# A change to a kernel

A Trainium2 kernel in raw Bass. Each change is traced through the code before it is run; then its result is given, and at the end why.

## The inputs

From the reference program:

~~~python
D_MODEL = 1024
BATCH = 1
SEQ = 512
DEPTH = 1
CHUNK = 64
RWKV_HEADS = 16
RWKV_HEAD_DIM = 64
RWKV_DIM = RWKV_HEADS * RWKV_HEAD_DIM
DECAY_LORA = 64
ICL_LORA = 64
GATE_LORA = 128
RWKV_COLS = 3 * RWKV_DIM + DECAY_LORA + ICL_LORA + GATE_LORA
RWKV_SPLITS = (RWKV_DIM, 2 * RWKV_DIM, 3 * RWKV_DIM, 3 * RWKV_DIM + DECAY_LORA, 3 * RWKV_DIM + DECAY_LORA + ICL_LORA)
GN_EPS = 64e-5
ATT_HQ = 16
ATT_HKV = 4
ATT_GROUP = ATT_HQ // ATT_HKV
ATT_DH = 64
WINDOW = 128
WINDOW_CHUNKS = WINDOW // CHUNK
Q_COLS = ATT_HQ * ATT_DH
KV_COLS = ATT_HKV * ATT_DH
QKV_COLS = Q_COLS + 2 * KV_COLS
N_BRANCH = 2
GATE_COLS = N_BRANCH * D_MODEL
IN_COLS = RWKV_COLS + QKV_COLS + GATE_COLS
D_FF = 2816
CONV_WIDTH = 3
RMS_EPS = 1e-6
NEG_INF = -1e30
kernel_name = 'hybrid_rwkv7_swa_sink_convffn'
_drawn_inputs = setup_inputs
def setup_inputs(seed: int = 0) -> dict:
    key = jax.random.key(seed)
    ks = jax.random.split(key, 32)
    f32 = jnp.float32
    L = DEPTH
    def nrm(k, shape, scale):
        return jax.random.normal(k, shape, f32) * scale
    return {
        'x': nrm(ks[0], (BATCH, SEQ, D_MODEL), 1.0),
        'norm1_g': 1.0 + nrm(ks[1], (L, D_MODEL), 0.05),
        'w_in': nrm(ks[2], (L, D_MODEL, IN_COLS), D_MODEL ** -0.5),
        'rwkv_mu': jax.random.uniform(ks[3], (L, RWKV_COLS), f32),
        'w0': jax.random.uniform(ks[4], (L, RWKV_DIM), f32, -6.0, 0.0),
        'w2': nrm(ks[5], (L, DECAY_LORA, RWKV_DIM), 0.1),
        'a0': nrm(ks[6], (L, RWKV_DIM), 0.5),
        'a2': nrm(ks[7], (L, ICL_LORA, RWKV_DIM), ICL_LORA ** -0.5),
        'g2': nrm(ks[8], (L, GATE_LORA, RWKV_DIM), GATE_LORA ** -0.5),
        'k_k': 0.85 + nrm(ks[9], (L, RWKV_DIM), 0.05),
        'k_a': 1.0 + nrm(ks[10], (L, RWKV_DIM), 0.05),
        'r_k': nrm(ks[11], (L, RWKV_HEADS, RWKV_HEAD_DIM), 0.1),
        'lnx_w': 1.0 + nrm(ks[12], (L, RWKV_DIM), 0.05),
        'lnx_b': nrm(ks[13], (L, RWKV_DIM), 0.02),
        'b_qkv': nrm(ks[14], (L, QKV_COLS), 0.02),
        'attn_sink': nrm(ks[15], (L, ATT_HQ), 1.0),
        'gate_b': nrm(ks[16], (L, GATE_COLS), 0.1),
        'w_proj_a': nrm(ks[17], (L, RWKV_DIM, D_MODEL), RWKV_DIM ** -0.5),
        'w_proj_b': nrm(ks[18], (L, Q_COLS, D_MODEL), Q_COLS ** -0.5),
        'w_out': nrm(ks[19], (L, D_MODEL, D_MODEL), D_MODEL ** -0.5),
        'norm2_g': 1.0 + nrm(ks[20], (L, D_MODEL), 0.05),
        'w_up': nrm(ks[21], (L, D_MODEL, 2 * D_FF), D_MODEL ** -0.5),
        'conv_w': nrm(ks[22], (L, CONV_WIDTH, 2 * D_FF), CONV_WIDTH ** -0.5),
        'conv_b': nrm(ks[23], (L, 2 * D_FF), 0.02),
        'w_down': nrm(ks[24], (L, D_FF, D_MODEL), D_FF ** -0.5),
        'normf_g': 1.0 + nrm(ks[25], (D_MODEL,), 0.05),
    }
def setup_inputs(seed=0):
    import zlib
    import numpy as np
    out = dict(_drawn_inputs(seed))
    spreads = {}
    factors = {'w2': 4.484,
     'k_k': 4.216,
     'k_a': 3.26,
     'lnx_w': 3.757,
     'lnx_b': 8.0,
     'b_qkv': 4.393,
     'attn_sink': 8.0,
     'gate_b': 4.425,
     'conv_b': 4.033}
    for name, (base, spread) in spreads.items():
        noise = np.random.default_rng([zlib.crc32(name.encode()), seed]).standard_normal(out[name].shape)
        drawn = base * np.exp(spread * noise) if base else spread * noise
        out[name] = __import__('jax').numpy.asarray(drawn.astype(out[name].dtype))
    for name, factor in factors.items():
        out[name] = (out[name] * factor).astype(out[name].dtype)
    return out
~~~

## The kernel

This version passes the check below. Parts that the changes do not touch are left out, as marked.

~~~python
from contextlib import ExitStack, contextmanager
import numpy as np
import concourse.bass as bass
from concourse import mybir
F32 = mybir.dt.float32
F32R = mybir.dt.float32r
F16 = mybir.dt.float16
U32 = mybir.dt.uint32
ALU = mybir.AluOpType
ACT = mybir.ActivationFunctionType
AX = mybir.AxisListType.X
P = 128
T = 512
D = 1024
KT = D // P
NT = T // P
C = 128
HD = 64
PAIRS = 8
DFF = 2816
FT = DFF // P
RW = 3328
QKV = 1536
AC = 64
LEVELS = 7
# ... lines 26 to 31 stand in the diff
N_AUX, N_QKV, N_RKV, N_GATE, N_PROJ, N_OUT, N_UP = 0, 2, 14, 38, 54, 70, 78
# ... lines 33 to 40 stand in the diff
                  ("cw0", 2 * FT), ("cw1", 2 * FT), ("cw2", 2 * FT), ("cb", 2 * FT)):
    PARAMS[_name] = (N_PAR, _n)
    N_PAR += _n
PAR_ROWS = (126, 88, 88)
class Chain:
    def __init__(self, eng, sem):
        self.eng, self.sem, self.base, self.k = eng, sem, 0, 0
# ... lines 48 to 59 left out
def build(nc, x, norm1_g, w_in, rwkv_mu, w0, w2, a0, a2, g2, k_k, k_a, r_k, lnx_w, lnx_b,
          b_qkv, attn_sink, gate_b, w_proj_a, w_proj_b, w_out, norm2_g, w_up, conv_w,
          conv_b, w_down, normf_g, out):
    with ExitStack() as ctx:
        def sb(name, shape, dt=F32):
            return ctx.enter_context(nc.sbuf_tensor(name, shape, dt))
        def sem(name):
            return ctx.enter_context(nc.semaphore(name))
        ident = sb("ident", [P, P])
# ... lines 69 to 83 left out
        eps_col = sb("eps_col", [P, 2])
# ... lines 85 to 89 left out
        raw = sb("raw", [P, RAW, KT, P])
        whi = sb("whi", [P, HL, KT, P], F32R)
        wlo = sb("wlo", [P, HL, KT, P], F32R)
        stat = sb("stat", [P, 16])
# ... lines 94 to 98 left out
        K = 1024
        def size(shape, dt):
            return (int(np.prod(shape[1:])) * (2 if dt == F16 else 4) + 31) // 32 * 32
        def at(off, name, shape, dt=F32):
            assert off + size(shape, dt) <= arena_bytes, name
            return nc.alloc_sbuf_tensor_at(name, shape, dt, offset=base + off)
# ... lines 105 to 112 left out
        XHL, ZR, QR, KVR = 0, 32 * K, 80 * K, 96 * K
# ... lines 114 to 175 left out
        mh = at(ZR, "mh", [P, KT, T], F32R)
        ml = at(QR, "ml", [P, KT, T], F32R)
        gl = at(PREP, "gl", [P, 2, 2, T])
        gs = at(PREP + 12 * K + 32, "gs", [P, 2, 2, T])
        ta = at(KVR + 8 * K, "ta", [P, 2, T])
        xblk = at(KVR + 12 * K, "xblk", [P, 2, NT, P])
        hh = at(ZR, "hh", [P, FT, T], F32R)
        hl = at(ZR + 2 * K * FT, "hl", [P, FT, T], F32R)
        X1 = ZR + 4 * K * FT
        x1 = at(X1, "x1", [P, KT, T])
# ... lines 186 to 199 stand in the diff
        loaded = [sem(f"loaded{b}") for b in range(RAW)]
        w_hi = sem("w_hi")
        w_lo = sem("w_lo")
        slot_done = sem("slot_done")
        ps_free = sem("ps_free")
# ... lines 205 to 216 left out
        x_sq = sem("x_sq")
        x_inv = sem("x_inv")
# ... lines 219 to 294 left out
        ml_ready = sem("ml_ready")
        xblk_in = [sem(f"xblk_in{b}") for b in range(2)]
        sq1_ready = sem("sq1_ready")
        res_ps = sem("res_ps")
# ... lines 299 to 305 left out
        xnh_ready = sem("xnh_ready")
        xnl_ready = sem("xnl_ready")
        silu_ready = sem("silu_ready")
        h_ready = sem("h_ready")
# ... lines 310 to 326 stand in the diff
        w_q_v = w_in[0, :, RW:RW + D].rearrange("(k p) (h t c) -> h p k t c", p=P, h=2, c=HD)
        w_k_v = w_in[0, :, RW + D:RW + QKV].rearrange("(k p) (b h t c) -> b h p k t c", p=P, b=2,
                                                      h=2, c=HD)
        x_v = x[0].rearrange("(j p) c -> p j c", p=P)
        out_v = out[0].rearrange("(j p) c -> p j c", p=P)
        def flat(ap):
            return ap.rearrange("p a b -> p (a b)")
# ... lines 334 to 337 left out
        def load_values(n, b):
            return (n - b) * 8 + 32
        block = ctx.enter_context(nc.Block())
        @block.sync
        def _(sp):
            def load(n, b, pieces, reuse=True):
                if reuse:
                    sp.wait_ge(w_lo, n - 3)
                for dst, src in pieces:
                    sp.dma_start(dst, src).then_inc(loaded[b], 16)
            def by_k(b, src, kn=KT):
                h = kn // 2
                return [(raw[:, b, 0:h, :], src[:, 0:h]), (raw[:, b, h:kn, :], src[:, h:kn])]
            def by_col(b, lo, hi):
                return [(raw[:, b, :, 0:HD], lo), (raw[:, b, :, HD:P], hi)]
            for j in range(NT):
                sp.dma_start(xt[:, j, :], x_v[:, j, :]).then_inc(x_in[j], 16)
# ... lines 355 to 360 left out
            for h in range(2):
                dst = rows[:, 0, h * HD:(h + 1) * HD]
                sp.dma_start(dst[o:o + 8], bqv[h]).then_inc(rows_in, 16)
                sp.dma_start(dst[o + 8:o + 10], bkv[0][h]).then_inc(rows_in, 16)
                sp.dma_start(dst[o + 10:o + 12], bkv[1][h]).then_inc(rows_in, 16)
# ... lines 366 to 382 left out
            with sp.Fori(0, 4) as i:
                for u in range(4):
                    b = (2 + u) % RAW
                    cols = bass.ts(i * 2 + u // 2, P)
                    if u % 2:
                        pieces = by_k(b, w_pa_v[:, :, cols])
                    else:
                        pieces = [(raw[0:HD, b], w_pb_v[0][:, :, cols]),
                                  (raw[HD:P, b], w_pb_v[1][:, :, cols])]
                    load(i * 4 + N_PROJ + u, b, pieces)
            with sp.Fori(0, 2) as i:
                for u in range(4):
                    b = (2 + u) % RAW
                    load(i * 4 + N_OUT + u, b, by_k(b, w_out_v[:, :, bass.ts(i * 4 + u, P)]))
            with sp.Fori(0, FT // 2) as i:
                for u in range(4):
# ... lines 399 to 416 stand in the diff
            chain = Chain(pool, pool_chain)
            def diagonal(t, value):
                chain(pool.memset(t[:, :], 0.0))
                chain(pool.affine_select(out=t[:, :], in_=t[:, :], compare_op=ALU.not_equal,
                                         fill=value, base=0, pattern=[[-1, P]],
                                         channel_multiplier=1))
            diagonal(ident, 1.0)
            pool.wait_ge(pool_chain, chain.k)
            pool.memset(eps_col[:, 0:1], 1e-6).then_inc(consts, 1)
            for name, src in (("ka", k_a[0]), ("rk", r_k[0].rearrange("h d -> (h d)")),
# ... lines 427 to 430 left out
            for i in range(3):
                src = conv_w[0][i].rearrange("(n p) -> n p", p=P)
                dst = rows[(i % 2) * 44:(i % 2) * 44 + 44, 1 + i // 2, :]
                pool.dma_start(dst, src).then_inc(rows_in_pool, 16)
# ... lines 435 to 444 left out
            for b in range(2):
                for u in range(4):
                    g, ii = divmod(u, 2)
                    src = sv[b][g][ii:ii + 1].to_broadcast([HD, 2])
# ... lines 449 to 486 left out
            def attention_out(c):
                pool.wait_ge(o_done, c + 1)
                cols = slice(c * AC, (c + 1) * AC)
                pool.dma_start(attn[:, :, cols], q[:, :, cols]).then_inc(q_stored, 16)
            def gate_out(t):
                pool.wait_ge(ps_free, N_GATE + t + 1)
# ... lines 493 to 501 left out
            def attention_back(i):
# ... lines 503 to 506 left out
                dst = qb[:, 2 * i:2 * i + 2, :] if i < 3 else q67[:, :, :]
                pool.dma_start(dst, attn[:, 2 * i:2 * i + 2, :]).then_inc(q_back[i], 16)
# ... lines 509 to 548 left out
            for m in range(2):
                pool.dma_start(xblk[:, m], x_v[:, :, bass.ts(m, P)]).then_inc(xblk_in[m], 16)
            with pool.Fori(0, 3) as i:
                for u in range(2):
                    pool.wait_ge(slot_done, i * 2 + N_OUT + u + 1)
                    pool.dma_start(xblk[:, u], x_v[:, :, bass.ts(i * 2 + 2 + u, P)])\
                        .then_inc(xblk_in[u], 16)
            pool.dma_start(gf[:, :], normf_g.rearrange("(o n) -> o n", o=1).to_broadcast([P, D]))\
                .then_inc(gf_in, 16)
            pool.wait_ge(gf_in, 16)
        @block.scalar
        def _(act):
            chain = Chain(act, act_chain)
            def split(n, b, hb, first=False):
                act.wait_ge(loaded[b], load_values(n, b))
# ... lines 564 to 569 stand in the diff
                              ("w0", w0[0]), ("a0", a0[0]), ("kk", k_k[0]), ("bg", gate_b[0])):
                o, n = PARAMS[name]
                act.dma_start(rows[o:o + n, 0, :], src.rearrange("(n p) -> n p", p=P))\
                    .then_inc(g1_in if name == "g1" else rows_in, 16)
            act.wait_ge(consts, 1)
            table(ACT.Sqrt)
            for j in range(NT):
                if j == 2:
                    act.wait_ge(par_t, 1)
                    act.activation(par[:, 0:KT], ps[7][:, 0:KT], ACT.Copy).then_inc(g1_ready, 1)
# ... lines 580 to 587 stand in the diff
            for k in range(KT):
                act.wait_ge(x_t, k + 1)
                act.activation(xh[:, k, :], ps[k][:, :], ACT.Copy,
                               scale=col["g1"][:, k:k + 1]).then_inc(xh_ready, 1)
            split(1, 1, 1, first=True)
            act.wait_ge(par_t, 2)
            act.activation(par[:, KT:N_PAR], ps[7][:, KT:N_PAR], ACT.Copy).then_inc(par_ready, 1)
            def keep(dst, n, bank, mt):
                act.wait_ge(slot_done, n + 1)
                act.activation(dst, ps[bank][:, :], ACT.Copy, scale=omu[:, mt:mt + 1] if
                               isinstance(mt, int) else omu[:, bass.ds(mt, 1)]).then_inc(half_read, 1)
# ... lines 599 to 604 left out
            act.wait_ge(ps_free, 2)
# ... lines 606 to 608 left out
            def biased(dst, n, bank, func, bias):
                act.wait_ge(slot_done, n + 1)
                act.activation(dst, ps[bank][:, :], func, bias=bias).then_inc(ps_free, 1)
            oq = PARAMS["bq"][0]
            act.wait_ge(ps_free, N_QKV)
# ... lines 614 to 619 left out
            def window(c):
                act.activation(qc[:, :, :], q[:, :, bass.ds(c * AC, AC)], ACT.Copy,
                               scale=HD ** -0.5).then_inc(win_in, 1)
# ... lines 623 to 625 left out
            def values_back(c):
                act.wait_ge(vtok_ps, c + 1)
                act.activation(vtok[:, :, :, :],
                               ps[4][:, 0:2 * P].rearrange("p (g h v) -> p g h v", g=2, h=2),
                               ACT.Copy).then_inc(vtok_ready, 1)
            def exponentials(c):
                act.wait_ge(sc_ready, c + 1)
                for u in range(8):
                    act.activation(sc[:, u, :], sc[:, u, :], ACT.Exp, bias=nmx[:, u:u + 1],
                                   accum_out=den[:, u:u + 1])
# ... lines 636 to 642 left out
            def key_norm(n, bank=6):
                act.wait_ge(ss_ps, n + 1)
                act.activation(knorm[:, :], ps[bank][:, 0:2 * NT], ACT.Sqrt).then_inc(norm_ready, 1)
            def key_norm_back(n, bank=6):
                act.wait_ge(kn_ps, n + 1)
                act.activation(kqn[:, :], ps[bank][:, :], ACT.Copy).then_inc(kqn_ready, 1)
            def decay_tanh(n, bank=6):
                act.wait_ge(lora_ps, n * 2 + 1)
                act.activation(t0[:, :], ps[bank][:, :], ACT.Tanh, scale=0.5,
                               bias=whalf[:, n:n + 1]).then_inc(tanh_ready, 1)
            def rate_tanh(n, bank=5):
                act.wait_ge(lora_ps, n * 2 + 2)
                act.activation(t1[:, :], ps[bank][:, :], ACT.Tanh, scale=0.5,
                               bias=ahalf[:, n:n + 1]).then_inc(tanh_ready, 1)
            def exponentials_of(n):
# ... lines 658 to 662 left out
                act.activation(ei[:, :], t0[:, :], ACT.Exp, scale=-1.0).then_inc(exps_ready, 1)
                table(ACT.Sqrt)
            def norm_square(d):
                act.wait_ge(out_ps, 2 * d + 2)
                act.activation(ysq[:, :], ps[6][:, :], ACT.Square).then_inc(ysq_ready, 1)
# ... lines 668 to 685 left out
            def token_copies(n):
# ... lines 687 to 689 left out
                act.activation(flat(btok), ps[0][:, :], ACT.Copy).then_inc(tok_ready, 1)
                act.wait_ge(tok_ps, n * 3 + 3)
                act.activation(flat(ktok), ps[1][:, :], ACT.Copy).then_inc(tok_ready, 1)
            def score_copy(n):
                act.wait_ge(g_ready, n * 8 + 4)
                act.activation(n1[:, :, :, :], gb[:, :, :, 0:C], ACT.Copy).then_inc(n1_ready, 1)
            def hi_part(dst, src, i):
                act.activation(flat(dst[:, 2 * i:2 * i + 2]), flat(src[:, 2 * i:2 * i + 2]),
                               ACT.Copy).then_inc(yh_ready, 1)
            def group(t, g):
                return t[:, 2 * g:2 * g + 2].rearrange("p j h t -> p (j h t)")
            def invert(n, d, following):
                def transposed(lv):
                    for g in range(2):
                        act.wait_ge(x_ps, n * (2 * LEVELS - 2) + (2 * lv + g - 1))
                        dst = high_half(group(xx, g), lv)
                        src = high_half(ps[2 * g + 1][:, :], lv)
                        act.activation(dst, src, ACT.Copy).then_inc(x_ready, 1)
# ... lines 708 to 727 left out
                for g in range(2):
                    act.wait_ge(r_ps, n * 2 + g + 1)
                    act.activation(v1[:, 2 * g:2 * g + 2].rearrange("p j h t -> p (j h t)"),
                                   ps[2 * g][:, :], ACT.Copy).then_inc(r_ready, 1)
# ... lines 732 to 741 left out
            for u in range(4):
# ... lines 743 to 746 left out
                if u == 1:
                    act.wait_ge(ps_free, N_QKV + 10)
# ... lines 749 to 752 left out
            act.wait_ge(ps_free, N_RKV)
            values(0)
            for t in range(RKV_TILES):
# ... lines 756 to 774 left out
                if t == 12:
                    act.wait_ge(ps_free, N_RKV + 9)
# ... lines 777 to 813 left out
            act.activation(flat(ybh[:, 6:8]), flat(q67), ACT.Copy).then_inc(yh_ready, 1)
            act.activation(yah[:, 6, :], z[:, 6, :], ACT.Copy).then_inc(yh_ready, 1)
# ... lines 816 to 819 left out
            act.activation(yah[:, 7, :], z[:, 7, :], ACT.Copy).then_inc(yh_ready, 1)
            def projections(i, first=False):
                for u in range(4):
                    n, m = i * 4 + N_PROJ + u, i * 2 + u // 2
                    if u % 2 == 0:
                        act.wait_ge(gate_in[u // 2], i * 32 + 32)
                        act.activation(flat(gs[:, u // 2]), flat(gl[:, u // 2]), ACT.Sigmoid)\
                            .then_inc(gate_ready, 1)
                    if u or not first:
                        split(n + 2, u % RAW, u % 2)
                    if u % 2:
# ... lines 831 to 836 stand in the diff
            for i in range(2):
                for u in range(4):
                    n, m = i * 4 + N_OUT + u, i * 4 + u
                    act.wait_ge(res_ps, m + 1)
                    act.activation(x1[:, m, :], ps[2 + u % 2][:, :], ACT.Copy)\
# ... lines 842 to 847 stand in the diff
                    act.activation(xnh[:, m, :], x1[:, m, :], ACT.Copy,
                                   scale=col["gn2"][:, m:m + 1]).then_inc(xnh_ready, 1)
                split(i * 4 + N_OUT + 5, 3, 1)
            table(ACT.Sqrt)
            act.wait_ge(tot_ps, 1)
            act.activation(stat[:, 0:NT], ps[2][:, 0:NT], ACT.Sqrt, scale=1.0 / D,
# ... lines 854 to 859 stand in the diff
                    split(n + 2, u % RAW, u % 2)
                    act.wait_ge(ps_free, n + 1)
                    c, half = (cg, cv)[u % 2], (u % 2) * FT
                    act.activation(c[:, :], sq1[:, u % 2, :], ACT.Identity,
                                   scale=par[:, bass.ds(j + (PARAMS["cw2"][0] + half), 1)],
                                   bias=par[:, bass.ds(j + (PARAMS["cb"][0] + half), 1)])\
                        .then_inc(half_read, 1)
                    act.wait_ge(conv_done, i * 4 + u + 1)
                    if u % 2 == 0:
                        act.activation(cg[:, :], cg[:, :], ACT.Silu).then_inc(silu_ready, 1)
                    else:
# ... lines 871 to 924 stand in the diff
            dve.wait_ge(g1_ready, 1)
            for k in range(KT):
                dve.wait_ge(xh_ready, k + 1)
                dve.scalar_tensor_tensor(xl[:, k, :], ps[k][:, :], col["g1"][:, k:k + 1],
                                         xh[:, k, :].bitcast(F32), ALU.mult, ALU.subtract)\
                    .then_inc(xl_ready, 1)
            split(1, 1, 1)
            dve.wait_ge(par_ready, 1)
            dve.tensor_scalar(whalf[:, :], col["w0"], 0.5, None, ALU.mult)
            dve.tensor_scalar(ahalf[:, :], col["a0"], 0.5, None, ALU.mult)
# ... lines 935 to 937 left out
            def shift(dst, n, bank, mt):
                dve.wait_ge(half_read, n + 1 if isinstance(n, int) and n < 2 else n - (N_RKV - 2) + 1)
                dve.scalar_tensor_tensor(dst[:, 1:T], ps[bank][:, 0:T - 1],
                                         par[:, bass.ds(mt + om, 1)], dst[:, 1:T], ALU.mult,
                                         ALU.add).then_inc(ps_free, 1)
# ... lines 943 to 949 left out
            def maxima(c):
                mask = notfirst[:, bass.ds(c * AC, P)].unsqueeze(1).to_broadcast([P, 4, P])
                dve.wait_ge(scores_ps, 2 * c + 2)
                for half in range(2):
                    last = dve.tensor_tensor(sc[:, half:8:2, :],
# ... lines 955 to 1017 left out
            def value_tokens(n):
# ... lines 1019 to 1021 left out
                dve.tensor_copy(flat(vp), ps[2][:, :]).then_inc(vp_ready, 1)
# ... lines 1023 to 1034 left out
            def masked(n, f):
                j0, h = (f % 4) // 2 * 2, f % 2
                dst = (gb, gk)[f // 4][:, j0:j0 + 2, h, :]
# ... lines 1038 to 1045 left out
            def add_bonus(d):
                dve.wait_ge(bonus_ps, d + 1)
                dst, bank = (tile(d + 8), 5) if d < PAIRS - 1 else (bp[:, :], 2)
# ... lines 1049 to 1053 left out
            def with_bonus(d):
                product = tile(d + 8) if d < PAIRS - 1 else bp[:, :]
# ... lines 1056 to 1121 left out
            def scan(d, pieces):
# ... lines 1123 to 1126 left out
                for j in range(NT):
# ... lines 1128 to 1133 left out
                    if j < NT - 1:
                        dve.wait_ge(s_ps, d * (NT - 1) + j + 1)
                        dve.scalar_tensor_tensor(stm[:, (j + 1) % 2, :], ps[4 + j % 2][:, 0:P],
                                                 carry[:, d % 2, j + 1:j + 2], headones[:, :],
                                                 ALU.mult, ALU.mult).then_inc(s_ready, 1)
# ... lines 1139 to 1141 left out
            def y_lo(t, i, order):
                dst, src, hi = ((yal, z, yah), (ybl, qb, ybh))[t]
# ... lines 1144 to 1159 left out
            dve.wait_ge(ps_free, N_RKV)
# ... lines 1161 to 1211 left out
            def projections(i, first=False):
                for u in range(4):
# ... lines 1214 to 1216 left out
                    dve.wait_ge(slot_done, n + 1)
                    if u % 2 == 0:
                        dve.wait_ge(gate_ready, m + 1)
                        dve.tensor_tensor(ta[:, u // 2, :], ps[7 if first and u == 0 else 0][:, :],
                                          gs[:, u // 2, 1, :],
                                          ALU.mult).then_inc(ps_free, 1)
                    else:
                        dve.tensor_tensor(gs[:, u // 2, 0, :], ps[1][:, :], gs[:, u // 2, 0, :],
                                          ALU.mult).then_inc(ps_free, 1)
                        dve.wait_ge(ps_free, n + 1)
                        dve.tensor_tensor(ta[:, u // 2, :], ta[:, u // 2, :], gs[:, u // 2, 0, :],
                                          ALU.add).then_inc(mix_ready, 1)
# ... lines 1229 to 1235 left out
            for i in range(2):
                for u in range(4):
                    n, m = i * 4 + N_OUT + u, i * 4 + u
                    dve.wait_ge(slot_done, n + 1)
                    dve.wait_ge(res_ready, m + 1)
                    dve.tensor_tensor(x1[:, m, :], ps[u % 2][:, :], x1[:, m, :], ALU.add)\
                        .then_inc(ps_free, 1)
# ... lines 1243 to 1249 left out
                    dve.scalar_tensor_tensor(xnl[:, m, :], x1[:, m, :], col["gn2"][:, m:m + 1],
                                             xnh[:, m, :].bitcast(F32), ALU.mult, ALU.subtract)\
                        .then_inc(xnl_ready, 1)
# ... lines 1253 to 1259 left out
            with chain.loop(FT // 2, 4) as i:
                for u in range(4):
                    n, j = i * 4 + N_UP + u, i * 2 + u // 2
                    c, src, half = (cg, cv)[u % 2], sq1[:, u % 2, :], (u % 2) * FT
                    dve.wait_ge(slot_done, n + 1)
                    dve.tensor_tensor(src, ps[u % 2][:, :], rs1[:, :], ALU.mult)\
                        .then_inc(ps_free, 1)
# ... lines 1267 to 1272 left out
                    dve.scalar_tensor_tensor(
                        c[:, 2:T], sq1[:, u % 2, 0:T - 2],
                        par[:, bass.ds(j + (PARAMS["cw0"][0] + half), 1)], c[:, 2:T],
                        ALU.mult, ALU.add).then_inc(conv_done, 1)
                    if u % 2:
                        dve.wait_ge(conv_done, i * 4 + u + 1)
                        dve.wait_ge(silu_ready, j + 1)
                        dve.tensor_tensor(cv[:, :], cv[:, :], cg[:, :], ALU.mult)\
                            .then_inc(h_ready, 1)
                        dve.wait_ge(hh_ready, j + 1)
                        dve.tensor_tensor(hl[:, bass.ds(j, 1), :], cv[:, :],
# ... lines 1284 to 1327 stand in the diff
                def __init__(self, n, bank, hi, lo, free):
                    self.n, self.bank, self.hi, self.lo, self.free, self.k = n, bank, hi, lo, free, 0
                def __call__(self, count):
                    n, hb, o = self.n, self.n % HL, ps[self.bank][:, :]
                    for _ in range(count):
                        k = self.k
                        if k == 0:
                            pe.wait_ge(w_lo, n + 1)
                            pe.wait_ge(ps_free, self.free)
                        pe.matmul(o, whi[:, hb, k, :], self.hi(k), start=k == 0, stop=False)
# ... lines 1338 to 1340 left out
                        if k == KT - 1:
                            ins.then_inc(slot_done, 1)
                        self.k = k + 1
            def product(n, hb, bank, hi, lo, kn=KT, first=True, last=True, tile_n=None, ready=None):
                pe.wait_ge(w_lo, n + 1)
                if first and tile_n is not None:
                    pe.wait_ge(ps_free, tile_n - 1)
                for k in range(kn):
                    if ready:
                        ready(k)
                    pe.matmul(ps[bank][:, :], whi[:, hb, k, :], hi(k), start=first and k == 0,
                              stop=False)
                    pe.matmul(ps[bank][:, :], whi[:, hb, k, :], lo(k), start=False, stop=False)
                    ins = pe.matmul(ps[bank][:, :], wlo[:, hb, k, :], hi(k), start=False,
                                    stop=last and k == kn - 1)
                ins.then_inc(slot_done, 1)
# ... lines 1357 to 1362 stand in the diff
                for k in range(KT):
                    ins = pe.transpose(ps[k][:, j * P:(j + 1) * P], xt[:, j, k * P:(k + 1) * P],
                                       ident[:, :])
                    if j == NT - 1:
                        ins.then_inc(x_t, 1)
            def xs(t):
                return lambda k: t[:, k, :]
            product(0, 0, 0, xs(xh), xs(xl), ready=lambda k: pe.wait_ge(xl_ready, k + 1))
# ... lines 1371 to 1404 left out
            def small_products(n, banks=(6, 5)):
                cols = slice(n * P, (n + 1) * P)
# ... lines 1407 to 1440 left out
            def scores(n, d, fill):
                pe.wait_ge(ops_ready, n + 1)
                if n == 0:
                    pe.wait_ge(ps_free, N_FILL)
                for f in range(0, 8, 2):
                    src, j0 = (bp, kp)[f // 4], f % 4
# ... lines 1447 to 1470 left out
                for b, src in ((0, bp), (1, kp)):
                    turned(b, src).then_inc(tok_ps, 1)
# ... lines 1473 to 1640 left out
            for t in range(RKV_TILES):
# ... lines 1642 to 1653 left out
                if t - 1 in CHUNK_TILE:
# ... lines 1655 to 1658 left out
                    for u in range(8):
                        if u % 4 == 0:
                            pe.wait_ge(pt_ready, c * 2 + u // 4 + 1)
                        g, ii, half = u // 4, (u // 2) % 2, u % 2
# ... lines 1663 to 1709 left out
            def projection(i, u):
                n = i * 4 + N_PROJ + u
                hi, lo = ((ybh, ybl), (yah, yal))[u % 2]
                product(n, u % 2, u % 2, xs(hi), xs(lo), tile_n=n)
            for u in range(2, 4):
                projection(0, u)
# ... lines 1716 to 1734 stand in the diff
                    pe.wait_ge(acc_ready, 9)
                    for j in range(NT):
                        ins = pe.matmul(ps[2][:, j:j + 1], rs1[:, j * P:(j + 1) * P], ones[:, 0:1],
                                        start=True, stop=True)
                    ins.then_inc(tot_ps, 1)
                pe.wait_ge(xnl_ready, k + 1)
                first(1)
            pe.wait_ge(rms_ready, 2)
            for j in range(NT):
# ... lines 1744 to 1749 stand in the diff
            for u in range(1, 4):
                up_tile(0, u)
# ... lines 1752 to 1778 stand in the diff
def kernel(**inputs):
    import concourse.bacc as bacc
    from concourse.bass_utils import run_bass_kernel_spmd
    nc = bacc.Bacc("TRN2", target_bir_lowering=False, num_devices=1)
# ... lines 1783 to 1791 left out
~~~

## The check

Each version is built for the chip and then run in the instruction-level simulator with its race detector on. The run must end, and the outputs must be finite and agree with the reference within bounds. A version can fail by a data race, a semaphore race, a deadlock, NaN or inf, wrong values, a read of memory that it has not written, or a refusal by the build. The simulator fills memory that was never written with NaN and refuses most reads of bytes that still belong to an earlier tile.

## Change 1, to the kernel above

~~~diff
--- before.py
+++ after.py
@@ -26,6 +26,7 @@
 CHUNK_TILE = (1, 3, 5, 7, 9, 11, 13, 15)
 RKV_TILES = 17
 FILL_BANK = (7, 4, 7)
+WARM = 24
 HALF_EXP = float(-0.5 * np.exp(-0.5))
 NEG = -1e30
 RAW, HL = 4, 2
@@ -33,8 +34,8 @@
 N_FILL = N_RKV + RKV_TILES
 FILL_V = N_GATE - N_FILL
 N_DOWN = N_UP + 2 * FT
-N_END = N_DOWN + 3 * KT
-DOWN_K = (8, 8, FT - 16)
+N_END = N_DOWN + FT
+RESIDENT = FT - 4
 PARAMS, N_PAR = {}, 0
 for _name, _n in (("g1", 8), ("gn2", 8), ("mu", 26), ("w0", 8), ("a0", 8), ("kk", 8), ("ka", 8),
                   ("rk", 8), ("lw", 8), ("lb", 8), ("bq", 12), ("bg", 16),
@@ -186,14 +187,15 @@
         sq1 = at(X1 + 16 * K, "sq1", [P, 2, T])
         rs1 = at(X1 + 20 * K, "rs1", [P, T])
         ot = at(X1 + 16 * K, "ot", [P, 2, T])
-        junk2 = at(X1 + 23 * K, "junk2", [P, NT, P])
-        ysums = at(X1 + 22 * K, "ysums", [P, NT, KT])
+        junk2 = at(X1 + 22 * K, "junk2", [P, D])
         xnh = at(XHL, "xnh", [P, KT, T], F32R)
         xnl = at(XHL + 16 * K, "xnl", [P, KT, T], F32R)
         cg = at(X1 + 22 * K, "cg", [P, T])
         cv = at(X1 + 24 * K, "cv", [P, T])
         gf = at(X1 + 26 * K, "gf", [P, D])
         yt = at(XHL, "yt", [P, NT, D])
+        whx = at(XHL + 16 * K, "whx", [P, 2, KT, P], F32R)
+        wlx = at(XHL + 24 * K, "wlx", [P, 2, KT, P], F32R)
         gates = nc.dram_tensor("gates_scratch", (16, P, T), F32, kind="Internal").ap()
         attn = nc.dram_tensor("attn_scratch", (P, KT, T), F32, kind="Internal").ap()
         ps = [ctx.enter_context(nc.psum_tensor(f"ps{b}", [P, T], F32)) for b in range(8)]
@@ -310,17 +312,20 @@
         hh_ready = sem("hh_ready")
         hl_ready = sem("hl_ready")
         gf_in = sem("gf_in")
-        y_t = sem("y_t")
+        x1_t = sem("x1_t")
+        x1t_ready = sem("x1t_ready")
+        y_done = sem("y_done")
+        y_sum = sem("y_sum")
+        y_sq = sem("y_sq")
+        y_total = sem("y_total")
+        y_rms = sem("y_rms")
+        y_inv = sem("y_inv")
         y_gained = sem("y_gained")
-        ysum_ready = sem("ysum_ready")
-        y_sq = sem("y_sq")
-        y_sq_half = sem("y_sq_half")
-        y_rms = sem("y_rms")
         out_ready = [sem(f"out_ready{e}") for e in range(2)]
         stored = sem("stored")
         w_in_v = w_in[0].rearrange("(k p) c -> p k c", p=P)
         w_up_v = w_up[0].rearrange("(k p) c -> p k c", p=P)
-        w_down_v = w_down[0].rearrange("(k p) c -> p k c", p=P)
+        w_down_v = w_down[0].rearrange("(k p) (h c) -> k p h c", p=P, h=2)
         w_out_v = w_out[0].rearrange("(k p) c -> p k c", p=P)
         w_pa_v = w_proj_a[0].rearrange("(k p) c -> p k c", p=P)
         w_pb_v = w_proj_b[0].rearrange("(h k p) c -> h p k c", h=2, p=HD)
@@ -399,18 +404,18 @@
                     b = (2 + u) % RAW
                     src = w_up_v[:, :, (u % 2) * DFF:][:, :, bass.ts(i * 2 + u // 2, P)]
                     load(i * 4 + N_UP + u, b, by_k(b, src))
-            with sp.Fori(0, 2) as i:
-                for u in range(12):
-                    b = (2 + u) % RAW
-                    m, s = divmod(u, 3)
-                    src = w_down_v[:, 8 * s:8 * s + DOWN_K[s], bass.ts(i * 4 + m, P)]
-                    load(i * 12 + N_DOWN + u, b, by_k(b, src, DOWN_K[s]))
+            for u in range(FT):
+                b = (2 + u) % RAW
+                load(N_DOWN + u, b, [(flat(raw[:, b, 4 * h:4 * h + 4, :]), w_down_v[u][:, h])
+                                     for h in range(2)])
             h = D // 2
-            for j, cols, e, count in ((0, slice(0, h), 0, 1), (0, slice(h, D), 0, 2),
-                                      (1, slice(0, D), 1, 1), (2, slice(0, D), 0, 3),
-                                      (3, slice(0, D), 1, 2)):
-                sp.wait_ge(out_ready[e], count)
-                sp.dma_start(out_v[:, j, cols], yt[:, j, cols]).then_inc(stored, 16)
+            for j in range(NT - 1):
+                sp.wait_ge(out_ready[0], j + 1)
+                sp.dma_start(out_v[:, j, :], yt[:, j, :]).then_inc(stored, 16)
+            for half in range(2):
+                sp.wait_ge(out_ready[half], (NT, 1)[half])
+                sp.dma_start(out_v[:, NT - 1, half * h:(half + 1) * h], ot[:, half, :])\
+                    .then_inc(stored, 16)
             sp.wait_ge(stored, 16 * (NT + 1))
         @block.gpsimd
         def _(pool):
@@ -564,6 +569,15 @@
                 if not first:
                     act.wait_ge(slot_done, n - 1)
                 act.activation(flat(whi[:, hb]), flat(raw[:, b]), ACT.Copy).then_inc(w_hi, 1)
+            def split_down(u):
+                n = N_DOWN + u
+                if u in (RESIDENT, RESIDENT + 1):
+                    act.wait_ge(loaded[n % RAW], load_values(n, n % RAW))
+                    act.wait_ge(slot_done, N_DOWN)
+                    act.activation(flat(whx[:, u % 2]), flat(raw[:, n % RAW]), ACT.Copy)\
+                        .then_inc(w_hi, 1)
+                else:
+                    split(n, n % RAW, u % 2)
             def table(func):
                 act.activation(spare[:, :], eps_col[:, 0:1], func)
             for name, src in (("g1", norm1_g[0]), ("gn2", norm2_g[0]), ("mu", rwkv_mu[0]),
@@ -580,8 +594,9 @@
                 act.wait_ge(x_in[j], 16)
                 chain(act.activation(junk[:, :], xt[:, j, :], ACT.Square,
                                      accum_out=stat[:, j:j + 1]))
-                if j % 2:
-                    act.activation(stat[:, 3 + j:5 + j], stat[:, j - 1:j + 1], ACT.Sqrt,
+                if j:
+                    lo = 0 if j == 1 else j
+                    act.activation(stat[:, 4 + lo:5 + j], stat[:, lo:j + 1], ACT.Sqrt,
                                    scale=1.0 / D, bias=eps_col[:, 0:1]).then_inc(x_sq, 1)
             split(0, 0, 0, first=True)
             act.wait_ge(g1_ready, 1)
@@ -831,6 +846,9 @@
                         act.wait_ge(mix_ready, m + 1)
                         act.activation(mh[:, bass.ds(m, 1), :], ta[:, u // 2, :].unsqueeze(1),
                                        ACT.Copy).then_inc(mh_ready, 1)
+            def x1_turned(m):
+                act.wait_ge(x1_t, m + 1)
+                act.activation(x1[:, m, :], ps[4 + m % 2][:, :], ACT.Copy).then_inc(x1t_ready, 1)
             projections(0, first=True)
             with act.Fori(1, 4) as i:
                 projections(i)
@@ -842,6 +860,8 @@
                         .then_inc(res_ready, 1)
                     if u < 3:
                         split(n + 2, u % RAW, u % 2)
+                    if m >= 2:
+                        x1_turned(m - 2)
                     act.wait_ge(ps_free, n + 1)
                     act.wait_ge(acc_ready, m + 1)
                     act.activation(sq1[:, 0, :], x1[:, m, :], ACT.Square).then_inc(sq1_ready, 1)
@@ -854,6 +874,8 @@
                            bias=eps_col[:, 0:1]).then_inc(rms_ready, 1)
             act.wait_ge(rms_ps, 1)
             act.activation(rs1[:, :], ps[3][:, :], ACT.Copy).then_inc(rs_ready, 1)
+            for m in (KT - 2, KT - 1):
+                x1_turned(m)
             with act.Fori(0, FT // 2) as i:
                 for u in range(4):
                     n, j = i * 4 + N_UP + u, i * 2 + u // 2
@@ -871,54 +893,42 @@
                         act.wait_ge(h_ready, j + 1)
                         act.activation(hh[:, bass.ds(j, 1), :], cv[:, :], ACT.Copy)\
                             .then_inc(hh_ready, 1)
-            def squares(t):
-                act.wait_ge(y_t, t + 1)
-                if t:
-                    act.wait_ge(y_sq, t)
-                for j in range(NT):
-                    ins = act.activation(junk2[:, j, :], ps[2 + t % 2][:, j * P:(j + 1) * P],
-                                         ACT.Square, accum_out=ysums[:, j, t:t + 1])
-                ins.then_inc(y_sq, 1)
             table(ACT.Sqrt)
-            for u in range(24):
-                if u < 22:
-                    split(N_DOWN + u + 2, u % RAW, u % 2)
-                if u % 3 == 0 and u:
-                    squares(u // 3 - 1)
-            act.wait_ge(y_t, KT)
-            act.wait_ge(y_sq, KT - 1)
-            for j in range(NT):
-                if j == NT // 2:
-                    act.wait_ge(y_gained, KT)
-                ins = act.activation(junk2[:, j, :],
-                                     ps[3 + j // 2][:, (j % 2) * P:(j % 2 + 1) * P], ACT.Square,
-                                     accum_out=ysums[:, j, KT - 1:KT])
-                if j == NT // 2 - 1:
-                    ins.then_inc(y_sq_half, 1)
-            ins.then_inc(y_sq, 1)
-            act.wait_ge(ysum_ready, 1)
-            act.activation(stat[:, 4:8], stat[:, 0:4], ACT.Sqrt, scale=1.0 / D,
-                           bias=eps_col[:, 0:1]).then_inc(y_rms, 1)
-            act.wait_ge(ysum_ready, 2)
-            act.wait_ge(y_gained, KT + 1)
-            for j in (1, 3):
-                act.activation(yt[:, j, :], yt[:, j, :], ACT.Copy, scale=stat[:, 8 + j:9 + j])\
-                    .then_inc(out_ready[1], 1)
+            for u in range(2, FT):
+                split_down(u)
+            def rms(j):
+                act.activation(stat[:, 4 + j:5 + j], stat[:, j:j + 1], ACT.Sqrt, scale=1.0 / D,
+                               bias=eps_col[:, 0:1]).then_inc(y_rms, 1)
+            for j in range(NT - 1):
+                act.wait_ge(y_sum, 2 * j + 2)
+                chain(act.activation(junk2[:, :], yt[:, j, :], ACT.Square,
+                                     accum_out=stat[:, j:j + 1]))
+                rms(j)
+            for half in range(2):
+                act.wait_ge(y_sum, 2 * (NT - 1) + 1 + half)
+                act.activation(junk2[:, half * T:(half + 1) * T],
+                               yt[:, NT - 1, half * T:(half + 1) * T], ACT.Square,
+                               accum_out=stat[:, 12 + half:13 + half]).then_inc(y_sq, 1)
+            act.wait_ge(y_total, 1)
+            rms(NT - 1)
+            act.wait_ge(y_inv, NT)
+            act.wait_ge(y_gained, 2)
+            act.activation(ot[:, 1, :], ot[:, 1, :], ACT.Copy, scale=stat[:, 7 + NT:8 + NT])\
+                .then_inc(out_ready[1], 1)
         @block.vector
         def _(dve):
             chain = Chain(dve, dve_chain)
-            def split(n, b, hb):
+            def split(n, b, hb, lo=wlo, hi=whi):
                 dve.wait_ge(w_hi, n + 1)
-                dve.tensor_tensor(flat(wlo[:, hb]), flat(raw[:, b]), flat(whi[:, hb]).bitcast(F32),
+                dve.tensor_tensor(flat(lo[:, hb]), flat(raw[:, b]), flat(hi[:, hb]).bitcast(F32),
                                   ALU.subtract).then_inc(w_lo, 1)
             def lo_part(dst, src, hi, s, k):
                 dve.tensor_tensor(dst, src, hi.bitcast(F32), ALU.subtract).then_inc(s, k)
-            for half in range(2):
-                dve.wait_ge(x_sq, half + 1)
-                dve.reciprocal(stat[:, 8 + 2 * half:10 + 2 * half],
-                               stat[:, 4 + 2 * half:6 + 2 * half]).then_inc(x_inv, 1)
-                dve.wait_ge(x_inv, half + 1)
-                for j in (2 * half, 2 * half + 1):
+            for i, (lo, hi) in enumerate(((0, 2), (2, 3), (3, 4))):
+                dve.wait_ge(x_sq, i + 1)
+                dve.reciprocal(stat[:, 8 + lo:8 + hi], stat[:, 4 + lo:4 + hi]).then_inc(x_inv, 1)
+                dve.wait_ge(x_inv, i + 1)
+                for j in range(lo, hi):
                     dve.tensor_scalar(xt[:, j, :], xt[:, j, :], stat[:, 8 + j:9 + j], None,
                                       ALU.mult).then_inc(x_scaled, 1)
             split(0, 0, 0)
@@ -1284,44 +1294,43 @@
                                           hh[:, bass.ds(j, 1), :].bitcast(F32),
                                           ALU.subtract).then_inc(hl_ready, 1)
             dve.wait_ge(gf_in, 16)
-            def gained(t):
-                dve.wait_ge(y_sq, t + 1)
-                cols = slice(t * P, (t + 1) * P)
-                dve.tensor_tensor(yt[:, :, cols],
-                                  ps[2 + t % 2][:, :].rearrange("p (j c) -> p j c", c=P),
-                                  gf[:, cols].unsqueeze(1).to_broadcast([P, NT, P]),
-                                  ALU.mult).then_inc(y_gained, 1)
-            for u in range(24):
+            for u in range(2, FT):
                 n = N_DOWN + u
-                if u < 22 and u != 11:
-                    split(n + 2, u % RAW, u % 2)
-                if u % 3 == 0 and u:
-                    gained(u // 3 - 1)
-                if u % 3 == 2:
-                    m = u // 3
-                    dve.wait_ge(slot_done, n + 1)
-                    dve.tensor_tensor(ot[:, m % 2, :], x1[:, m, :], ps[m % 2][:, :], ALU.add)\
-                        .then_inc(ps_free, 1)
-                if u == 11:
-                    split(n + 2, u % RAW, u % 2)
-            last = slice((KT - 1) * P, KT * P)
-            dve.wait_ge(y_t, KT)
-            for b in (1, 0):
-                if b == 0:
-                    dve.wait_ge(y_sq_half, 1)
-                dve.tensor_tensor(yt[:, 2 * b:2 * b + 2, last],
-                                  ps[3 + b][:, 0:2 * P].rearrange("p (j c) -> p j c", c=P),
-                                  gf[:, last].unsqueeze(1).to_broadcast([P, 2, P]),
-                                  ALU.mult).then_inc(y_gained, 1)
-            dve.wait_ge(y_sq, KT)
-            dve.tensor_reduce(stat[:, 0:4], ysums[:, :, :], AX, ALU.add).then_inc(ysum_ready, 1)
-            dve.wait_ge(y_rms, 1)
-            dve.reciprocal(stat[:, 8:12], stat[:, 4:8]).then_inc(ysum_ready, 1)
-            dve.wait_ge(ysum_ready, 2)
-            dve.wait_ge(y_gained, KT + 1)
-            for j, cols in ((0, slice(0, D // 2)), (0, slice(D // 2, D)), (2, slice(0, D))):
-                dve.tensor_scalar(yt[:, j, cols], yt[:, j, cols], stat[:, 8 + j:9 + j], None,
-                                  ALU.mult).then_inc(out_ready[0], 1)
+                if u in (RESIDENT, RESIDENT + 1):
+                    split(n, n % RAW, u % 2, wlx, whx)
+                else:
+                    split(n, n % RAW, u % 2)
+            def added(j, half):
+                dve.wait_ge(y_done, 2 * j + half + 1)
+                dve.tensor_tensor(
+                    yt[:, j, half * T:(half + 1) * T].rearrange("p (m c) -> p m c", c=P),
+                    ps[2 * j + half][:, :].rearrange("p (m c) -> p m c", c=P),
+                    x1[:, 4 * half:4 * half + 4, j * P:(j + 1) * P], ALU.add).then_inc(y_sum, 1)
+            def inverse(j):
+                dve.wait_ge(y_rms, j + 1)
+                dve.reciprocal(stat[:, 8 + j:9 + j], stat[:, 4 + j:5 + j]).then_inc(y_inv, 1)
+                dve.wait_ge(y_inv, j + 1)
+            dve.wait_ge(x1t_ready, KT)
+            for j in range(NT - 1):
+                for half in range(2):
+                    added(j, half)
+                inverse(j)
+                dve.scalar_tensor_tensor(yt[:, j, :], yt[:, j, :], stat[:, 8 + j:9 + j], gf[:, :],
+                                         ALU.mult, ALU.mult).then_inc(out_ready[0], 1)
+            j = NT - 1
+            for half in range(2):
+                cols = slice(half * T, (half + 1) * T)
+                added(j, half)
+                dve.wait_ge(y_sum, 2 * j + half + 1)
+                dve.tensor_tensor(ot[:, half, :], yt[:, j, cols], gf[:, cols], ALU.mult)\
+                    .then_inc(y_gained, 1)
+            dve.wait_ge(y_sq, 2)
+            dve.tensor_tensor(stat[:, j:j + 1], stat[:, 12:13], stat[:, 13:14], ALU.add)\
+                .then_inc(y_total, 1)
+            inverse(j)
+            dve.wait_ge(y_gained, 1)
+            dve.tensor_scalar(ot[:, 0, :], ot[:, 0, :], stat[:, 8 + j:9 + j], None, ALU.mult)\
+                .then_inc(out_ready[0], 1)
         @block.tensor
         def _(pe):
             class Tile:
@@ -1357,6 +1366,8 @@
             pe.wait_ge(consts, 1)
             pe.wait_ge(g1_in, 16)
             pe.transpose(ps[7][:, 0:KT], rows[0:KT, 0, :], ident[0:KT, 0:KT]).then_inc(par_t, 1)
+            for _ in range(WARM):
+                pe.transpose(ps[6][:, 0:P], ident[:, :], ident[:, :])
             pe.wait_ge(g1_ready, 1)
             for j in range(NT):
                 pe.wait_ge(x_scaled, j + 1)
@@ -1716,19 +1727,28 @@
             with pe.Fori(1, 4) as i:
                 for u in range(4):
                     projection(i, u)
-            with pe.Fori(0, 2) as i:
-                for u in range(4):
-                    n, m = i * 4 + N_OUT + u, i * 4 + u
-                    def step(k):
-                        if u == 0:
-                            pe.wait_ge(ml_ready, k + 1)
-                        if k == 1:
-                            pe.wait_ge(xblk_in[u % 2], (i * 2 + u // 2) * 16 + 16)
-                            for j in range(NT):
-                                ins = pe.transpose(ps[2 + u % 2][:, j * P:(j + 1) * P],
-                                                   xblk[:, u % 2, j, :], ident[:, :])
-                            ins.then_inc(res_ps, 1)
-                    product(n, u % 2, u % 2, xs(mh), xs(ml), tile_n=n, ready=step)
+            def turn_x1(m):
+                pe.wait_ge(xnl_ready, m + 1)
+                if m >= 2:
+                    pe.wait_ge(x1t_ready, m - 1)
+                for j in range(NT):
+                    ins = pe.transpose(ps[4 + m % 2][:, j * P:(j + 1) * P],
+                                       x1[:, m, j * P:(j + 1) * P], ident[:, :])
+                ins.then_inc(x1_t, 1)
+            for m in range(KT):
+                n, u = N_OUT + m, m % 4
+                def step(k):
+                    if m == 0:
+                        pe.wait_ge(ml_ready, k + 1)
+                    if k == 1:
+                        pe.wait_ge(xblk_in[u % 2], m // 2 * 16 + 16)
+                        for j in range(NT):
+                            ins = pe.transpose(ps[2 + u % 2][:, j * P:(j + 1) * P],
+                                               xblk[:, u % 2, j, :], ident[:, :])
+                        ins.then_inc(res_ps, 1)
+                    if k == 4 and m >= 2:
+                        turn_x1(m - 2)
+                product(n, u % 2, u % 2, xs(mh), xs(ml), tile_n=n, ready=step)
             first = Tile(N_UP, 0, xs(xnh), xs(xnl), N_UP - 1)
             for k in range(KT):
                 if k == 4:
@@ -1744,6 +1764,8 @@
                 ins = pe.transpose(ps[3][:, j * P:(j + 1) * P], rs1[:, j * P:(j + 1) * P],
                                    ident[:, :])
             ins.then_inc(rms_ps, 1)
+            for m in (KT - 2, KT - 1):
+                turn_x1(m)
             def up_tile(i, u):
                 n = i * 4 + N_UP + u
                 product(n, u % 2, u % 2, xs(xnh), xs(xnl), tile_n=n)
@@ -1752,27 +1774,33 @@
             with pe.Fori(1, FT // 2) as i:
                 for u in range(4):
                     up_tile(i, u)
-            def turn_output(t):
-                pe.wait_ge(ps_free, t + (N_DOWN + 1))
-                for j in range(NT):
-                    if t < KT - 1:
-                        dst = ps[2 + t % 2][:, j * P:(j + 1) * P]
-                    else:
-                        dst = ps[3 + j // 2][:, (j % 2) * P:(j % 2 + 1) * P]
-                    ins = pe.transpose(dst,
-                                       ot[:, t % 2, j * P:(j + 1) * P], ident[:, :])
-                ins.then_inc(y_t, 1)
-            def down(u):
-                n, (m, s) = N_DOWN + u, divmod(u, 3)
-                product(n, u % 2, m % 2, lambda k: hh[:, 8 * s + k, :],
-                        lambda k: hl[:, 8 * s + k, :], kn=DOWN_K[s], first=s == 0, last=s == 2,
-                        tile_n=N_DOWN + m,
-                        ready=(lambda k: pe.wait_ge(hl_ready, 8 * s + k + 1)) if m == 0 else None)
-            for u in range(24):
-                down(u)
-                if u % 3 == 0 and u:
-                    turn_output(u // 3 - 1)
-            turn_output(KT - 1)
+            def down(u, j, halves, last):
+                hi, lo = (whx, wlx) if u in (RESIDENT, RESIDENT + 1) else (whi, wlo)
+                hi, lo = flat(hi[:, u % 2]), flat(lo[:, u % 2])
+                toks = slice(j * P, (j + 1) * P)
+                for half in halves:
+                    o, cols = ps[2 * j + half][:, :], slice(half * T, (half + 1) * T)
+                    pe.matmul(o, hh[:, u, toks], hi[:, cols], start=u == 0, stop=False)
+                    pe.matmul(o, hl[:, u, toks], hi[:, cols], start=False, stop=False)
+                    ins = pe.matmul(o, hh[:, u, toks], lo[:, cols], start=False, stop=last)
+                    if last:
+                        ins.then_inc(y_done, 1)
+                return ins
+            for u in range(RESIDENT):
+                pe.wait_ge(w_lo, N_DOWN + u + 1)
+                pe.wait_ge(hl_ready, u + 1)
+                for j in (1, 2, 3, 0):
+                    if u == 0 and j == 0:
+                        pe.wait_ge(ps_free, N_DOWN)
+                    ins = down(u, j, (0, 1), False)
+                ins.then_inc(slot_done, 1)
+            for j in range(NT):
+                for halves in ((0, 1),) if j < NT - 1 else ((0,), (1,)):
+                    for u in range(RESIDENT, FT):
+                        if j == 0:
+                            pe.wait_ge(w_lo, N_DOWN + u + 1)
+                            pe.wait_ge(hl_ready, u + 1)
+                        down(u, j, halves, u == FT - 1)
 _INS = ["x", "norm1_g", "w_in", "rwkv_mu", "w0", "w2", "a0", "a2", "g2", "k_k", "k_a", "r_k",
         "lnx_w", "lnx_b", "b_qkv", "attn_sink", "gate_b", "w_proj_a", "w_proj_b", "w_out",
         "norm2_g", "w_up", "conv_w", "conv_b", "w_down", "normf_g"]
~~~

### Trace

1. Hunks in order.
- `WARM = 24`: a count.
- `N_END`, `RESIDENT = FT - 4`: FT = 22, so RESIDENT = 18. N_DOWN = 78 + 44 = 122.
- SBUF: `junk2` becomes [P, D] at X1+22K; `whx`, `wlx` are new at XHL+16K and +24K; `ysums` goes.
- Semaphores `x1_t`, `x1t_ready`, `y_done`, `y_sum`, `y_total`, `y_inv` are new; `w_down_v` is re-viewed by rows.
- sync: 22 down loads by row block, then five stores.
- scalar: `split_down`, first-stage Sqrt in three pieces, `x1_turned`, new tail.
- vector: `split` takes lo/hi, three reciprocals, new tail.
- tensor: 24 warm transposes into ps[6], `turn_x1` into banks 4/5, new `down` into all eight banks.

2. Start of the kernel. Does the Sqrt piece match its reciprocal? On ACT, j=1 gives lo=0: stat[4:6] from stat[0:2], x_sq 1. j=2: stat[6:7], x_sq 2. j=3: stat[7:8], x_sq 3. DVE's pairs (0,2), (2,3), (3,4) read the same columns at x_sq 1, 2, 3. x_scaled still reaches 4. The columns agree. What `Chain` does between the Square and the Sqrt is left out.

3. Warm transposes. They write ps[6][:, 0:P] from `ident`, after `pe.wait_ge(consts, 1)`. The next writer of ps[6] is the PE itself, through `pe.transpose(ps[k]...)`; the Trainium skill states that PE matmuls start and complete in program order. Nothing else reads the bank in between in the printed lines.

4. `turn_x1`. Does it overwrite x1[:, m] while someone needs it? PE waits `xnl_ready, m + 1`; DVE's xnl reads xnh, so ACT's xnh and the square before it are past. ACT then writes x1[:, m] after `x1_t, m + 1`.
First trip m=2: PE product of tile 72, k=4, turn_x1(0) waits xnl_ready 1, produced in iteration 0. ACT in iteration 2 does split(74), which waits slot_done 73, i.e. product 72 whole, which includes that turn. Then x1_turned(0) has x1_t 1.
Middle, m=5: turn_x1(3) waits x1t_ready 2; ACT has done x1_turned(2) in iteration 4, so the value is 3. Last: turns 6 and 7 come after rms_ps, waiting x1t_ready 5 and 6; six are done by the loop, and ACT runs x1_turned(6), (7) after the rs1 copy. No cycle here, and bank m%2 is guarded by `x1t_ready, m - 1`.

5. Down loads. Each has two pieces of [P, 512], 32 per load, matching `load_values`. 122 % 4 = 2, so b = (2+u)%4 is n%RAW. `w_down_v[u][:, h]` is [128, 512]. Load waits w_lo n-3. Consistent.

6. SBUF overlaps. yt is 16 KiB at XHL, over xnh; whx and wlx lie over xnl. The whx write waits `slot_done, N_DOWN`, meaning all up tiles are finished. yt is written after y_done, later still. junk2 ends at X1+26K, where gf begins. wlx is written by DVE after `w_hi, n + 1`, itself after that wait.

7. Down banks. Order j = 1, 2, 3, 0 starts with banks 2 and 3. Their earlier reader, the rs1 copy on ACT, precedes `rs_ready`, needed by the up tiles. Banks 4/5 were read by x1_turned, before ACT's splits of tile 122, on which PE waits through w_lo. Banks 0/1 wait `ps_free, N_DOWN`. Every bank gets start at u == 0 once. Fine.

8. Slot counts in the down phase. Who meets ACT's wait in `split`? The lines are `if not first: act.wait_ge(slot_done, n - 1)`. Tile n's completion makes slot_done n+1 (readers use `slot_done, n + 1`), so the wait asks for tile n-2 to be complete. In the down phase PE increments slot_done only in `for u in range(RESIDENT)`, once per u, for u = 0..17. The later loop calls `down(u, j, halves, u == FT - 1)`, whose only increment is `ins.then_inc(y_done, 1)`.

Start value is 122, confirmed by `split_down`'s own `slot_done, N_DOWN` as "all up tiles done". After u = 17 the value is 140, and nothing adds more.

9. Trips of ACT's `for u in range(2, FT)`:
- u=2: n=124, wait 123, met by down tile 0.
- u=10: n=132, wait 131, met by down tile 8.
- u=17: n=139, wait 138, met by down tile 15.
- u=18, 19: whx branch, wait 122, met.
- u=20: n=142, not in (18, 19), so `split(n, n % RAW, u % 2)` waits slot_done 141. The maximum is 140.
- u=21: n=143 would wait 142.

Question: could the base be one higher from an extra increment? `Tile` increments once at k == KT-1, `product` once per call, and every consumer in the printed lines pairs tile n with n+1. A surplus of one would let ACT and DVE read banks before completion in the passing kernel, so the count is taken as exact. The slot that u=20 overwrites was last used by u=16, for which 139 would have been enough; the wait names tile 18, which never signals slot_done.

10. Following it out. ACT stops at u=20 with w_hi at 142. DVE's split for n=142 waits w_hi 143 and stops. PE, in the final j=0 loop, runs u=18 and 19, then at u=20 waits `w_lo, N_DOWN + 21` = 143, with w_lo at 142. PE's remaining work holds no slot_done increment anyway. y_done never rises, no output is stored, and sync waits on out_ready. A closed wait among ACT, DVE and PE on every schedule.

11. Tail, briefly. DVE's `added` for half 0 waits y_done 2j+1, PE signalling in bank order for j < 3 and per half for j = 3. x1 slices [P, 4, 128] fit the 512 columns. y_inv, y_rms and y_sum counts match. None of this is reached.

12. Weighing. Steps 2 to 7 show no earlier fault. The slot_done shortfall of step 9 is certain and comes first: the run is expected to stall in the down phase with ACT waiting for 141.

Verdict before the run: it deadlocks (chance of passing: 4 in 100).

### Result

The version deadlocked.

~~~text
DeadlockException: Deadlock detected!
simulate(): machine quiescent with 8 timeline(s) still parked — deadlock:
  The program has branches, so an instruction said to be still to come may never run.
  Core 0: ACT is stuck at I-2245 (Activation, kernel.py:571): slot_done (Sem106) is 140 and must be >= 141. Everything found on this core that adds to it has run; PE I-9968 (Matmult, kernel.py:1785) is the last in program order.
  Core 0: SP is stuck at I-570 (DMACopy, kernel.py:414): out_ready0 (Sem235) is 0 and must be >= 1. DVE I-4236 (TensorScalarPtr, kernel.py:1318) would add 1, but comes 6 instructions after I-4225, where DVE is stuck; 3 more instructions would add to it.
  Core 0: DVE is stuck at I-4225 (TensorTensor, kernel.py:923): w_hi (Sem104) is 142 and must be >= 143. ACT I-2245 (Activation, kernel.py:571) would add 1, but ACT is stuck at it; 1 more instruction would add to it.
  Core 0: PE is stuck at I-9986 (EventSemaphore, just before kernel.py:1783): w_lo (Sem105) is 142 and must be >= 143. DVE I-4225 (TensorTensor, kernel.py:923) would add 1, but DVE is stuck at it; 1 more instruction would add to it.
  Core 0: PL is stuck at I-10087 (EventSemaphore, just after kernel.py:561): barrier_Pool_Activation_PE_DVE_SP_gather (Sem96) is 0 and must be >= 4. SP I-10084 (Drain, just after kernel.py:417) would add 1, but comes 6 instructions after I-570, where SP is stuck; 3 more instructions would add to it.
~~~

## Trying a fix

Steps 8 and 9 already found this: ACT is stuck at I-2245 because `slot_done` stays at 140 and `split` asks 141 at u=20. The repair must name the last reader of the reused half, down tile 16 (139), then 17 (140) for u=21, which is `n - 3`.

~~~diff
--- before.py
+++ after.py
@@ -565,8 +565,8 @@
         def _(act):
             chain = Chain(act, act_chain)
-            def split(n, b, hb, first=False):
+            def split(n, b, hb, first=False, back=1):
                 act.wait_ge(loaded[b], load_values(n, b))
                 if not first:
-                    act.wait_ge(slot_done, n - 1)
+                    act.wait_ge(slot_done, n - back)
                 act.activation(flat(whi[:, hb]), flat(raw[:, b]), ACT.Copy).then_inc(w_hi, 1)
             def split_down(u):
@@ -578,5 +578,5 @@
                         .then_inc(w_hi, 1)
                 else:
-                    split(n, n % RAW, u % 2)
+                    split(n, n % RAW, u % 2, back=1 if u < RESIDENT else 3)
             def table(func):
                 act.activation(spare[:, :], eps_col[:, 0:1], func)
~~~

Down tiles 16 and 17 raise `slot_done` to 139 and 140, exactly what u=20 and 21 now await, and tiles 18 and 19 use `whx` and `wlx`, so `whi` and `wlo` are free. DVE's split still follows `w_hi`. The risk is the tail, which has never run: the counts of `y_done`, `y_sum`, `y_rms` and `y_inv` agree, and the overlaps of `yt`, `ot` and `junk2` look ordered, but `Chain` is only partly printed. Chance of passing: 87 in 100.

The patched version passed the check.

The run confirms the two waits on `slot_done` and the tail that the stall had kept from running; the patched version was not run on a chip. The patch cures the fault: each wait still covers the last reader of its slot, adds no order and keeps the whole change. The unprinted part of `Chain`, on which the forecast leaned, gave no fault. The try's "must" is too strong: a `slot_done` increment after tiles 18 and 19 in the pass with `j == 0` would reach 141 and 142, and PE would meet neither wait of ACT on its way there. That repair was not run.

## Why change 1 failed

The rule is that a wait for a count which no remaining increment can reach never releases its waiter. It follows from the code's counts. The Trainium skill's page on debugging hangs names unsatisfiable semaphore waits as a cause of hangs, so a chip would hang too (not run).

Before the change every down tile went through `product`, whose `ins.then_inc(slot_done, 1)` ran once per tile, so `n - 1` was always reached.

The trace in hindsight. The trace's forecast of a deadlock was right, and steps 8 to 10 decided it.

Step 7 has one slip: "Their earlier reader, the rs1 copy on ACT" does not hold for bank 2. The rs1 copy reads `ps[3]`; bank 2's last printed reader is the Sqrt from `ps[2][:, 0:NT]`, which precedes that copy on ACT, so the conclusion stands. That step also names no earlier reader of banks 6 and 7, and the wait on `rs_ready` is left out of the print. Step 4 claims too much at m=5: no printed line orders `x1_turned(2)` before PE's `turn_x1(3)`, so `x1t_ready` may still be 2 there, but 2 is all that the wait asks for.

The stall settled nothing about the tail in step 11; the patched version keeps those lines and passed with them.

To carry over. When a change takes away some increments of a progress semaphore, such as those of a loop's last trips, work out its final value and compare it with every wait still computed from the tile number. For a reused slot, wait for its actual last user.
